# A change to a kernel

A Trainium2 kernel in raw Bass. Each change is traced through the code before it is run; then its result is given, and at the end why.

## The inputs

From the reference program:

~~~python
D_MODEL = 2048
BATCH = 1
SEQ = 256
DEPTH = 1
MIX_WIDTH = D_MODEL
DIFF_WIDTH = MIX_WIDTH // 2
MLA_WIDTH = MIX_WIDTH - DIFF_WIDTH
DH_DIFF = 64
DV_DIFF = 2 * DH_DIFF
H_DIFF = DIFF_WIDTH // DV_DIFF
QK_NOPE = 128
QK_ROPE = 64
QK_HEAD = QK_NOPE + QK_ROPE
V_MLA = 128
H_MLA = MLA_WIDTH // V_MLA
Q_LORA = 512
KV_LORA = 256
ROPE_THETA = 10000.0
D_FF = ((8 * D_MODEL + 3 * 256 - 1) // (3 * 256)) * 256
REL_BUCKETS = 32
REL_MAX_DIST = 128
Q_BLOCK = 128
EPS = 1e-6
Q_DIFF_COLS = H_DIFF * 2 * DH_DIFF
K_DIFF_COLS = H_DIFF * 2 * DH_DIFF
V_DIFF_COLS = H_DIFF * DV_DIFF
IN_COLS = Q_DIFF_COLS + K_DIFF_COLS + V_DIFF_COLS + Q_LORA + KV_LORA + QK_ROPE
MIX_WIDTH_2 = D_MODEL
GROUP_WIDTH = MIX_WIDTH_2 // 4
HEAD_DIM = 128
N_HEADS_PER_MIXER = GROUP_WIDTH // HEAD_DIM
CHUNK = 128
SHORT_CONV = 3
CONFORMER_CONV = 31
POOL_WINDOWS = (2, 4, 8, 16)
POOL_GROUP = GROUP_WIDTH // len(POOL_WINDOWS)
D_FF_2 = ((8 * D_MODEL // 3 + 255) // 256) * 256
PLE_DIM = 256
def setup_inputs(seed=0):
    out = dict(first_inputs(seed))
    for name, value in second_inputs(seed + 1).items():
        if name != "x":
            out[name + "_2"] = value
    return out
def setup_inputs(seed=0):
    import zlib
    import numpy as np
    out = dict(_drawn_inputs(seed))
    spreads = {}
    factors = {'g_norm1': 8.0,
     'g_q_diff': 8.0,
     'g_k_diff': 8.0,
     'lambda_vecs': 8.0,
     'g_subln': 24.021,
     'g_q_a': 8.0,
     'g_kv_a': 8.0,
     'g_q_mla': 8.0,
     'g_k_mla': 8.0,
     'g_norm2': 7.48,
     'sgu_ln_g_2': 49.6,
     'sgu_ln_b_2': 200.0,
     'sgu_b_2': 37.192,
     'cf_conv_b_2': 86.373,
     'cf_ln_g_2': 200.0,
     'cf_ln_b_2': 200.0,
     'norm_ple_g_2': 200.0,
     'norm_mix_g_2': 5.242,
     'pool_w_2': 3.689,
     'pool_scale_2': 8.0,
     'norm_ffn_g_2': 8.0,
     'p_2': 8.0,
     'w_ple_gate_2': 8.0,
     'w_ple_proj_2': 8.0}
    for name, (base, spread) in spreads.items():
        noise = np.random.default_rng([zlib.crc32(name.encode()), seed]).standard_normal(out[name].shape)
        drawn = base * np.exp(spread * noise) if base else spread * noise
        out[name] = __import__('jax').numpy.asarray(drawn.astype(out[name].dtype))
    for name, factor in factors.items():
        out[name] = (out[name] * factor).astype(out[name].dtype)
    return out
~~~

## The kernel

This version passes the check below. Parts that the changes do not touch are left out, as marked.

~~~python
import math
from contextlib import ExitStack
import concourse.bass as bass
import numpy as np
from concourse import mybir
F32 = mybir.dt.float32
F32R = mybir.dt.float32r
I32 = mybir.dt.int32
ALU = mybir.AluOpType
ACT = mybir.ActivationFunctionType
AX = mybir.AxisListType
P = 128
S = 256
TT = S // P
D = 2048
KT = D // P
NW = 512
PK = 2
UP = KT // PK
DFF = 5632
FFN_STEPS = DFF // NW
RAW, SPLIT = 6, 3
HEADS = 8
# ... lines 24 to 30 left out
EIGHTHS = 8
# ... lines 32 to 43 left out
AHEAD = SPLIT
GELU_C = math.sqrt(2.0 / math.pi)
CONF_TAPS, SHORT_TAPS = 31, 3
# ... lines 47 to 61 left out
def pool_matrices():
    s, t = np.arange(S)[:, None], np.arange(S)[None, :]
    out = []
    for w in POOL_WINDOWS:
        inside = ((s <= t) & (s > t - w)).astype(np.float64)
# ... lines 67 to 75 stand in the diff
        n += size
# ... lines 77 to 93 stand in the diff
LAT_TAIL = 832 - NW
def in1_piece(p):
    if p < UP * IN1_WOVEN:
        return p % IN1_WOVEN, p // IN1_WOVEN
    return p // UP, p % UP
def in1_end(r):
    return 1 + max(p for p in range(8 * UP) if in1_piece(p)[0] == r)
def in1_width(p):
# ... lines 102 to 108 stand in the diff
OUT2_PIECES = [(u, j) for first, end in ((0, 4), (4, 6), (6, 8)) for u in (0, 1) for j in range(first, end)] + \
# ... lines 110 to 117 stand in the diff
    return 4 + b % (3 if b < AUX["mix1"] else 4)
def aux_before(b):
    return next((k for k in range(b - 1, -1, -1) if aux_bank(k) == aux_bank(b)), None)
def build(nc, io):
    with ExitStack() as ctx:
        def sem(name):
            return ctx.enter_context(nc.semaphore(name))
        base = 16512
        def at(name, kb, shape, dt=F32):
            return nc.alloc_sbuf_tensor_at(name, shape, dt, offset=base + int(kb * 1024))
# ... lines 128 to 132 left out
        fm_hi = at("fm_hi", 68, [P, KT, S], F32R)
        fm_lo = at("fm_lo", 84, [P, KT, S], F32R)
        fm_t = at("fm_t", 84, [P, KT, S])
        gate = at("gate", 100, [P, D])
# ... lines 137 to 142 left out
        col_a, col_b, col_c = columns[:, 0:P], columns[:, P:P + 75], columns[:, 2 * P:2 * P + 4 * CONF_TAPS]
# ... lines 144 to 149 left out
        gain2 = at("gain2", 110.8125, [P, KT])
        shift2 = at("shift2", 110.875, [P, KT])
        unit_gain = at("unit_gain", 110.9375, [P, KT])
# ... lines 153 to 167 left out
        gate2 = at("gate2", 114, [P, D])
# ... lines 169 to 191 left out
        gate2_bias = at("gate2_bias", 122, [P, D])
# ... lines 193 to 199 left out
        mix_hi = at("mix_hi", 114, [P, KT, S], F32R)
        mix_lo = at("mix_lo", 162, [P, KT, S], F32R)
        z = at("z", 130, [P, TT, 4096])
        part = at("part", 16, [P, 2, 4, S])
# ... lines 204 to 211 left out
        sgu_rows = at("sgu_rows", 104, [P, 4, P])
        bn = at("bn", 106, [P, 8, 6])
        mean_var = at("mean_var", 106.25, [P, 8, 2])
# ... lines 215 to 224 stand in the diff
        ps = ctx.enter_context(nc.psum_tensor("ps", [P, 8, NW], F32))
        raw_landed = [sem(f"raw_landed{i}") for i in range(RAW)]
        hi_ready, lo_ready, pieces_used = sem("hi_ready"), sem("lo_ready"), sem("pieces_used")
        ada_landed = [sem(f"ada_landed{i}") for i in range(ADA)]
        ada_used, rows_ready, c_ready, ada_folded = sem("ada_used"), sem("rows_ready"), sem("c_ready"), sem("ada_folded")
        gated, h1_ready, lo_dve = sem("gated"), sem("h1_ready"), sem("lo_dve")
        unit_read, down_read = sem("unit_read"), sem("down_read")
        aux_filled, aux_drained = sem("aux_filled"), sem("aux_drained")
        stage_hi, stage_lo = sem("stage_hi"), sem("stage_lo")
        small_landed, x_landed, consts_ready = sem("small_landed"), sem("x_landed"), sem("consts_ready")
        gate_landed, bias_row_landed = [sem(f"gate_landed{i}") for i in range(ADA)], sem("bias_row_landed")
# ... lines 236 to 248 left out
        bias_used = sem("bias_used")
        tanh_done, hidden_ready, hidden_turned = sem("tanh_done"), sem("hidden_ready"), sem("hidden_turned")
        hid_hi_ready, hid_lo_ready = sem("hid_hi_ready"), sem("hid_lo_ready")
        out_landed = sem("out_landed")
        y_ready, sub_ready, sub_squared = sem("y_ready"), sem("sub_ready"), sem("sub_squared")
        pool_step, silu_step = sem("pool_step"), sem("silu_step")
        x_ready, x_cols, x_squared = sem("x_ready"), sem("x_cols"), sem("x_squared")
        block2_landed, sgu_masked, p_landed, final_landed = sem("block2_landed"), sem("sgu_masked"), sem("p_landed"), sem("final_landed")
        conf_ready, conf_padded, conf_centred = sem("conf_ready"), sem("conf_padded"), sem("conf_centred")
        sq_ready, conf_y, conf_silu = sem("sq_ready"), sem("conf_y"), sem("conf_silu")
        gelu_in, gelu_tanh, v_ready, su_ready = sem("gelu_in"), sem("gelu_tanh"), sem("v_ready"), sem("su_ready")
        short_ready, pooled_ready = sem("short_ready"), sem("pooled_ready")
# ... lines 261 to 266 stand in the diff
                for n, u in enumerate(order):
                    for j in range(UP):
                        p = FIRST[name] + n * UP + j
                        if name == "in2" and (n, j) == (0, RAW):
                            sp.wait_ge(x_cols, 4)
                            for dst, key in ((sgu_g, "sgu_ln_g_2"), (sgu_b, "sgu_ln_b_2")):
                                sp.dma_start(dst[:, :], bass.AP(io[key].tensor, 0, [[0, P], [1, NW]])).then_inc(block2_landed, 16)
                            sp.dma_start(sgu_rows[:, :, :], io["sgu_w_2"].rearrange("h t s -> t h s")).then_inc(block2_landed, 16)
                            sp.dma_start(pool_w[:, :, :], io["pool_w_2"].rearrange("g c d -> c g d")).then_inc(block2_landed, 16)
                            sp.dma_start(pool_m[:, :, :, :], io["pool_m"].rearrange("(t p) w s -> p t w s", p=P)).then_inc(block2_landed, 16)
                        piece(p, p % RAW, view, j, u)
            units("in2", io["w_in_2"], IN2_ORDER)
            for n, (u, j) in enumerate(OUT2_PIECES):
                p = FIRST["out2"] + n
# ... lines 281 to 293 stand in the diff
                sp.wait_ge(ready, n)
                sp.dma_start(out[:, t, h * 1024:(h + 1) * 1024], result[:, t, h * 1024:(h + 1) * 1024]).then_inc(out_landed, 16)
            sp.wait_ge(out_landed, 2 * TT * 16)
        def sp_ffn(sp, piece, name, g_view, u_view, d_view, between=None):
            f = FIRST[name]
            for m in range(2 * UP):
                if m == RAW and between:
                    between()
                piece(f + m, (f + m) % RAW, (g_view, u_view)[m // UP], m % UP, 0)
            with sp.Fori(0, FFN_STEPS - 1) as i:
                for m in range(24):
                    p = i * 24 + f + 16 + m
                    slot = (f + 16 + m) % RAW
                    if m < 16:
                        piece(p, slot, (g_view, u_view)[m // UP], m % UP, i + 1)
                    else:
                        d = m - 16
                        piece(p, slot, d_view, i * 2 + d % 2, d // 2)
            for d in range(8):
                p = f + 16 + 24 * (FFN_STEPS - 1) + d
                piece(p, p % RAW, d_view, (FFN_STEPS - 1) * 2 + d % 2, d // 2)
# ... lines 315 to 321 left out
        def _(sp):
            def piece(p, slot, view, j, u, width=NW):
                if not isinstance(p, int) or p >= RAW:
                    sp.wait_ge(pieces_used, p - RAW + 1)
                sp.dma_start(raw[:, slot, :, 0:width], weight_tile(view, u, j, width)).then_inc(raw_landed[slot], 16)
# ... lines 327 to 363 left out
            for h in range(HEADS):
                ada(ADA_FIRST[G_GATE] + 2 * h)
                ada(ADA_FIRST[G_GATE] + 2 * h + 1)
                if h + 2 < HEADS:
                    sp.wait_ge(bias_used, h + 1)
                    bias_load(h + 2)
            for k in range(HEADS + GATE2_RING):
                gate2_load(k)
# ... lines 372 to 384 stand in the diff
            f, o = FIRST["in2"], FIRST["out2"]
            following = [f + AHEAD + LATE]
            def his(end):
                splits(following[0], end)
                following[0] = end
            def squares_last(u):
                cols = slice(u * NW, (u + 1) * NW)
# ... lines 392 to 437 left out
            for k in range(2):
                act.wait_ge(aux_filled, AUX["pool_w"] + k + 1)
                for e in range(2):
                    g = 2 * k + e
                    last = act.activation(mix_part(3)[:, g, :], ps[:, aux_bank(AUX["pool_w"] + k), e * S:(e + 1) * S], ACT.Copy,
                                          scale=col_b[:, 48 + g:49 + g])
# ... lines 444 to 455 left out
            for k in range(2):
                act.wait_ge(aux_filled, AUX["su"] + k + 1)
                act.activation(mix_part(0)[:, 2 * k:2 * k + 2, :].rearrange("p k t -> p (k t)"), ps[:, aux_bank(AUX["su"] + k), :], ACT.Copy,
                               scale=0.5).then_inc(part_hi, 1)
# ... lines 460 to 466 left out
            act.activation(mix_part(1), part[:, 0, :, :], ACT.Copy).then_inc(part_hi, 1)
            his(o + 11)
            act.wait_ge(conf_y, 1)
            for b in range(4):
                last = act.activation(part[:, 1, b, :], conv[:, b, :], ACT.Tanh, scale=col_half[:, b:b + 1], bias=col_half[:, 4 + b:5 + b])
            last.then_inc(conf_silu, 1)
            his(o + 13)
            act.wait_ge(part_ready, 2)
# ... lines 475 to 486 stand in the diff
                    act.wait_ge(rstd_ready, 5)
                if u >= 2:
# ... lines 489 to 491 left out
                for t in range(TT):
                    if u == 3 and t == 0:
                        act.wait_ge(first_tile, 2)
                    elif u == 3:
                        act.wait_ge(pieces_used, PIECES)
# ... lines 497 to 503 left out
        def act_ffn(env, name, done, operand_while):
            act, split, splits, split_body = env
# ... lines 506 to 523 left out
            first = f + 2 * UP + AHEAD
# ... lines 525 to 531 left out
            hidden_hi(i + done + 1)
            gate_tanh(i, i * 24 + f + 24)
            split_body(i, first, 24, range(8, 20))
            hidden_hi(i + done + 2, last_hi, 0)
# ... lines 536 to 542 stand in the diff
        def _(act):
            def split(p, slot, hi_slot, rounds, width=NW):
                act.wait_ge(raw_landed[slot], rounds)
                if not isinstance(p, int) or p >= SPLIT:
                    act.wait_ge(pieces_used, p - SPLIT + 1)
                act.activation(w_hi[:, hi_slot, :, 0:width], raw[:, slot, :, 0:width], ACT.Copy).then_inc(hi_ready, 1)
            def splits(a, b, width=NW):
                for p in range(a, min(b, PIECES)):
                    split(p, p % RAW, p % SPLIT, 16 * (p // RAW + 1), width)
            def split_body(i, a, body, which):
                for m in which:
                    p = a + m
# ... lines 555 to 562 stand in the diff
                            last = act.activation(dst[:, kt, :], src, ACT.Copy, scale=scale)
                        else:
                            last = act.activation(dst[:, kt, :], src, ACT.Identity, scale=scale, bias=shift[:, kt:kt + 1])
                    last.then_inc(stage_hi, 1)
            def squares_x(before, u):
                act.wait_ge(x_cols, before + u + 1)
                cols = slice(u * NW, (u + 1) * NW)
# ... lines 570 to 572 left out
            def operand_while(p, unit_pieces, before, bank, gain, late=True, ahead=0):
                if not ahead:
                    splits(p + AHEAD, p + 2 * unit_pieces + AHEAD)
                for u in range(4):
                    squares_x(before, u)
                    following = p + (2 + u) * unit_pieces + AHEAD
                    if ahead and u == 0:
                        splits(following, following + 1)
                    if ahead and u == 3:
                        splits(p + 4 * unit_pieces + AHEAD + LATE, p + 4 * unit_pieces + AHEAD + LATE + ahead)
                    operand_hi(fm_hi, gain, 2 * u + 2, bank, 2 * u)
                    if u < 2:
                        splits(following + (ahead if u == 0 else 0), following + unit_pieces)
                    if u == 2 and late:
                        splits(p + 4 * unit_pieces + AHEAD, p + 4 * unit_pieces + AHEAD + LATE)
            def scale_second(q):
                act.activation(y[:, 0, q * NW:(q + 1) * NW], x[:, 0, q * NW:(q + 1) * NW], ACT.Copy,
                               scale=rstd[:, 0:1]).then_inc(y_scaled, 1)
# ... lines 591 to 719 left out
            for u in range(4):
                if u < 3:
                    splits(82 + 8 * u + AHEAD, 90 + 8 * u + AHEAD)
                cols = slice(u * NW, (u + 1) * NW)
                for t in range(TT):
# ... lines 725 to 738 stand in the diff
            rests(FIRST["in2"] + AHEAD, LO_MIX)
            pool.wait_ge(block2_landed, 5 * 16)
            pool.affine_select(out=sgu_rows[:, :, :], in_=sgu_rows[:, :, :], compare_op=ALU.is_ge, fill=0.0, base=0,
                               pattern=[[0, 4], [-1, P]], channel_multiplier=1).then_inc(sgu_masked, 1)
            pool.wait_ge(part_hi, 5)
# ... lines 744 to 755 stand in the diff
                half, steps = ROPE // 2, [0]
                def stepped(ins):
# ... lines 758 to 791 left out
            def rest(p, slot, hi_slot, width=NW):
                pool.wait_ge(hi_ready, p + 1)
                pool.tensor_tensor(w_lo[:, slot, :, 0:width], raw[:, slot, :, 0:width], w_hi[:, hi_slot, :, 0:width],
                                   ALU.subtract).then_inc(lo_ready, 1)
            def rests(a, b, width=NW):
                for p in range(a, min(b, PIECES)):
                    rest(p, p % RAW, p % SPLIT, width)
# ... lines 799 to 803 left out
            def ada(n):
# ... lines 805 to 808 left out
                pool.dma_start(ada_raw[:, n % ADA, :], io["w_ada"][n]).then_inc(ada_landed[n % ADA], 16)
# ... lines 810 to 813 left out
            pool.memset(unit_gain[:, :], 1.0).then_inc(consts_ready, 1)
            pool.wait_ge(pool_step, 1)
            pool.affine_select(out=ident[:, :], in_=ident[:, :], compare_op=ALU.not_equal, fill=1.0, base=0,
                               pattern=[[-1, P]], channel_multiplier=1).then_inc(consts_ready, 1)
# ... lines 818 to 823 stand in the diff
            dve, link, aux, rsqrt = env["dve"], env["link"], env["aux"], env["rsqrt"]
            mean_to_rstd, x_norm, operand_lo, copy_unit = env["mean_to_rstd"], env["x_norm"], env["operand_lo"], env["copy_unit"]
            f, o, lows = FIRST["in2"], FIRST["out2"], env["lows"]
# ... lines 827 to 971 left out
            conf = part[:, 1, :, :].rearrange("p k t -> p (k t)")
# ... lines 973 to 977 left out
            dve.scalar_tensor_tensor(mix_lo[:, 8:12, :].rearrange("p k t -> p (k t)"), conf, 0.5,
                                     mix_hi[:, 8:12, :].rearrange("p k t -> p (k t)"), ALU.mult, ALU.subtract).then_inc(part_lo, 1)
            for u in range(4):
# ... lines 981 to 990 stand in the diff
                if u:
# ... lines 992 to 1011 stand in the diff
                for t in range(TT):
                    e = emb_t[:, u % 2, t, :]
                    dve.wait_ge(emb_tanh, TT * u + t + 1)
                    link(dve.scalar_tensor_tensor(e, e, 1.0, emb[:, t, cols], ALU.add, ALU.mult))
                    if t == TT - 1:
                        dve.sem_inc(unit_read, 1)
                    dve.tensor_tensor(x[:, t, cols], x[:, t, cols], e, ALU.add).then_inc(x_cols, 1)
# ... lines 1019 to 1036 left out
        def dve_ffn(env, name, done, next_gain):
# ... lines 1038 to 1056 left out
            def add_down(m, d, end, pair=lambda d: 4 + 2 * (d % 2)):
                dve.wait_ge(pieces_used, end)
                cols = slice(d * NW, (d + 1) * NW)
                if not done:
                    for t in range(TT):
                        product = ps[:, pair(d) + t, :]
# ... lines 1063 to 1078 left out
            for d in range(4):
                add_down(i * 4 + 4 * done + d, d, i * 24 + f + 34 + 2 * d)
                if d == 1:
                    hidden_lo(i + done + 2, last_hi, last_lo, 0)
            f += 16 + 24 * (FFN_STEPS - 1)
            for d in range(4):
                m = 4 * (done + FFN_STEPS - 1) + d
# ... lines 1086 to 1093 stand in the diff
        @block.vector
        def _(dve):
            counts = {"step": 0, "aux": 0, "stage": OPERANDS["cq"], "low": LO_MIX}
            def link(ins):
                counts["step"] += 1
                ins.then_inc(step, 1)
                dve.wait_ge(step, counts["step"])
# ... lines 1101 to 1117 left out
            def norm_x():
                dve.wait_ge(sumsq_act, 5)
                link(dve.tensor_reduce(ssq[:, 0:2], x_sq.rearrange("p (t u) -> p t u", t=TT), AX.X, ALU.add))
                mean_to_rstd(2, D)
                dve.sem_inc(rstd_ready, 1)
                for q in range(4):
                    dve.tensor_scalar(y[:, 1, q * NW:(q + 1) * NW], x[:, 1, q * NW:(q + 1) * NW], rstd[:, 1:2], None,
                                      ALU.mult).then_inc(y_ready, 1)
# ... lines 1126 to 1133 left out
            def operand_lo(hi, lo, gain, banks, start=0):
                for k in range(start, banks):
                    bank = aux()
                    counts["stage"] += 1
                    dve.wait_ge(stage_hi, counts["stage"])
                    for kt in (2 * k, 2 * k + 1):
                        last = dve.scalar_tensor_tensor(lo[:, kt, :], bank[:, kt % 2 * S:(kt % 2 + 1) * S], gain[:, kt:kt + 1],
                                                        hi[:, kt, :], ALU.mult, ALU.subtract)
                    last.then_inc(stage_lo, 1)
                    dve.wait_ge(stage_lo, counts["stage"])
                    dve.sem_inc(aux_drained, 1)
            def h2_lo(k):
                bank = aux()
                counts["stage"] += 1
                dve.wait_ge(stage_hi, counts["stage"])
                if k >= 4:
                    dve.wait_ge(stage_lo, counts["stage"] - 4)
                for kt in (2 * k, 2 * k + 1):
                    last = dve.tensor_scalar(stage[:, k % 4, kt % 2 * S:(kt % 2 + 1) * S], bank[:, kt % 2 * S:(kt % 2 + 1) * S],
                                             gain2[:, kt:kt + 1], shift2[:, kt:kt + 1], ALU.mult, ALU.add)
                link(last)
                dve.sem_inc(aux_drained, 1)
                dve.tensor_tensor(fm_lo[:, 2 * k:2 * k + 2, :].rearrange("p k t -> p (k t)"), stage[:, k % 4, :],
                                  fm_hi[:, 2 * k:2 * k + 2, :].rearrange("p k t -> p (k t)"), ALU.subtract).then_inc(stage_lo, 1)
            def rest(p):
                slot, width = p % RAW, in1_width(p) if p < FIRST["q_b"] else NW
                dve.wait_ge(hi_ready, p + 1)
                dve.tensor_tensor(w_lo[:, slot, :, 0:width], raw[:, slot, :, 0:width], w_hi[:, p % SPLIT, :, 0:width],
                                  ALU.subtract).then_inc(lo_dve, 1)
# ... lines 1163 to 1171 left out
            def lows(end):
                for p in range(counts["low"], end):
                    rest(p)
                counts["low"] = max(counts["low"], end)
                if end == LO_POOL:
                    counts["low"] = LO_PLE
# ... lines 1178 to 1389 left out
            for s in range(2 * HEADS + 2):
# ... lines 1391 to 1410 left out
                if s in (13, 14):
                    t = s - 13
                    v = y[:, t, 0:1024].rearrange("p (h d) -> p h d", d=VW)
# ... lines 1414 to 1429 stand in the diff
                        gate2_piece(HEADS + k // 3)
# ... lines 1431 to 1436 stand in the diff
                        if t == 0:
                            dve.wait_ge(first_tile, 1)
                        else:
                            dve.wait_ge(pieces_used, end)
                        dve.tensor_tensor(evac2[:, t, :], ps[:, 2 * ((15 + u) % 2) + t, :], gate[:, cols], ALU.mult).then_inc(last_gated, 1)
                        dve.wait_ge(last_gated, t + 1)
                        dve.tensor_tensor(x[:, t, cols], x[:, t, cols], evac2[:, t, :], ALU.add).then_inc(x_ready, 1)
                    dve.wait_ge(x_ready, 5)
                    dve.sem_inc(unit_read, 1)
                    continue
                dve.wait_ge(pieces_used, end)
                for t in range(TT):
                    last = dve.tensor_tensor(evac2[:, t, :], ps[:, 2 * ((15 + u) % 2) + t, :], gate[:, u * NW:(u + 1) * NW], ALU.mult)
                last.then_inc(unit_read, 1)
                dve.wait_ge(unit_read, 16 + u)
                for t in range(TT):
# ... lines 1453 to 1472 stand in the diff
            pe, fill, turn_tiles, turn_y, product, unit, unit_by_tiles = (env[k] for k in ("pe", "fill", "turn_tiles", "turn_y", "product", "unit", "unit_by_tiles"))
            f = FIRST["in2"]
            def z_unit(n, part=None):
                if n == 0:
# ... lines 1477 to 1485 stand in the diff
                return lambda kt, t: tile[:, t, kt * P:(kt + 1) * P]
            def column_sums(tile):
# ... lines 1488 to 1490 left out
                last.then_inc(aux_filled, 1)
# ... lines 1492 to 1525 left out
            for t in range(TT):
# ... lines 1527 to 1530 left out
                last.then_inc(aux_filled, 1)
# ... lines 1532 to 1534 left out
            turn_tiles(2, token_tiles(work[:, 0, :].rearrange("p (t n) -> p t n", t=TT)))
            pe.wait_ge(su_ready, 1)
            turn_tiles(2, token_tiles(work[:, 1, :].rearrange("p (t n) -> p t n", t=TT)))
# ... lines 1538 to 1544 stand in the diff
            out_part(0, 2, range(4, 8))
            pe.wait_ge(unit_read, N_OUT1 + 8)
            turn_tiles(2, token_tiles(z[:, :, 1536:2048]))
# ... lines 1548 to 1556 left out
            env["turn_x"](4, 0)
            out_part(2, 18, range(4, 16))
# ... lines 1559 to 1591 stand in the diff
                pe.wait_ge(hidden_ready, n)
                for k in range(4):
# ... lines 1594 to 1597 left out
            def down(m, p, like, ds=range(4)):
                for d in ds:
                    pe.wait_ge(down_read, LEAD + m + d - 1)
# ... lines 1601 to 1622 left out
            pe.wait_ge(hid_lo_ready, done + FFN_STEPS)
            for d in range(4):
                if d >= 2:
                    pe.wait_ge(down_read, LEAD + m + d - 1)
                    env["turn_x"](8 if done else 0, d - 2)
# ... lines 1628 to 1635 stand in the diff
            def fill():
                b = counts["aux"]
                counts["aux"] += 1
# ... lines 1639 to 1642 left out
            def turn_tiles(banks, src, start=0):
                for k in range(start, banks):
                    bank = fill()
                    for e in range(2):
                        for t in range(TT):
                            last = pe.transpose(bank[:, e * S + t * P:e * S + (t + 1) * P], src(2 * k + e, t), ident[:, :])
                    last.then_inc(aux_filled, 1)
            def turn_y(n, start=0, banks=8):
                def src(kt, t):
                    if t == 0 and kt % 4 == 0:
                        pe.wait_ge(y_scaled, 4 * (n - 1) + kt // 4 + 1)
                        pe.wait_ge(y_ready, 4 * (n - 1) + kt // 4 + 1)
                    return y[:, t, kt * P:(kt + 1) * P]
                turn_tiles(banks, src, start)
            def product(hi, lo, kts, p, banks, width=NW, like=None, operand_after=None, mixers=False, part=None, tiles=range(TT)):
                like = p if like is None else like
                for kt in part or range(kts):
                    piece = like + kt // PK
# ... lines 1661 to 1663 left out
                    if kt % PK == 0:
                        if operand_after is not None:
                            pe.wait_ge(stage_lo, operand_after + kt // 2 + 1)
                        by_dve, count = low_count(piece)
# ... lines 1668 to 1676 left out
            def unit(r, hi, lo, kts, p, width=NW, operand_after=None, mixers=False, part=None):
                if r >= 2 and (part is None or part.start == 0):
                    pe.wait_ge(unit_read, r - 1)
                product(hi, lo, kts, p, (ps[:, 2 * (r % 2), :], ps[:, 2 * (r % 2) + 1, :]), width, None, operand_after, mixers, part)
            def unit_by_tiles(r, hi, lo, p, late):
                early = KT - PK * late
                unit(r, hi, lo, KT, p, part=range(0, early))
                banks = (ps[:, 2 * (r % 2), :], ps[:, 2 * (r % 2) + 1, :])
                product(hi, lo, KT, p, banks, part=range(early, KT), tiles=(0,)).then_inc(first_tile, 1)
                product(hi, lo, KT, p, banks, part=range(early, KT), tiles=(1,))
            def ada(n):
# ... lines 1688 to 1699 left out
                for q in range(4):
                    kt = 4 * m + q if group < EIGHTHS else m
# ... lines 1702 to 1711 left out
            def turn_columns(group):
                pe.wait_ge(rows_ready, group + 1)
                bank = fill()
                rows = mod_rows[:, group % 4, :] if group < G_SHIFT2 else half_rows[:, group - G_SHIFT2, :]
# ... lines 1716 to 1724 stand in the diff
                for q in range(4):
                    bank = fill()
                    pe.matmul(bank, ones[32 * q:32 * q + 1, :], row[32 * q:32 * q + 1, :], start=True, stop=True)\
                      .then_inc(aux_filled, 1)
            def turn_x(before, u):
# ... lines 1730 to 1733 left out
            def in1(p):
                r, j = in1_piece(p)
                bank, width = IN1_BANKS[r], in1_width(p)
                product(fm_hi, fm_lo, KT, p - j, (ps[:, bank, :], ps[:, bank + 1, :]), width, operand_after=OPERANDS["h1"],
                        part=range(PK * j, PK * j + PK))
# ... lines 1739 to 1879 left out
            for u in range(4):
                if u == 3:
                    unit_by_tiles(15 + u, fm_hi, fm_lo, FIRST["out1"] + UP * u, SPLIT)
                    continue
# ... lines 1884 to 1890 stand in the diff
WEIGHTS = ("w_in", "w_q_b", "w_kv_b", "w_out", "w_gate", "w_up", "w_down", "w_in_2", "w_out_2", "w_gate_2", "w_up_2", "w_down_2",
           "w_ple_proj_2", "w_ple_gate_2")
# ... lines 1893 to 1899 left out
    for first, end, part in ADA_GROUPS:
# ... lines 1901 to 1940 left out
    arrays, io, given = {}, {}, {}
# ... lines 1942 to 1949 left out
        io[name] = nc.dram_tensor(f"in_{name}", a.shape, F32, kind="ExternalInput").ap()
# ... lines 1951 to 1954 left out
~~~

## The check

Each version is built for the chip and then run in the instruction-level simulator with its race detector on. The run must end, and the outputs must be finite and agree with the reference within bounds. A version can fail by a data race, a semaphore race, a deadlock, NaN or inf, wrong values, a read of memory that it has not written, or a refusal by the build. The simulator fills memory that was never written with NaN and refuses most reads of bytes that still belong to an earlier tile.

## Change 1, to the kernel above

~~~diff
--- before.py
+++ after.py
@@ -67,9 +67,9 @@
         out.append(inside / np.minimum(t + 1, w) - (s == t))
     return np.stack(out, axis=1).astype(np.float32)
 def stages():
-    sizes = (("in1", 8 * UP), ("q_b", 3 * 2), ("kv_b", 4), ("out1", 4 * UP),
+    sizes = (("in1", 8 * UP), ("q_b", 3 * 2), ("kv_b", 4), ("out1", 4 * UP), ("ple_p", 4),
              ("ffn1", FFN_STEPS * (2 * UP + 4 * 2)), ("in2", 8 * UP), ("out2", 4 * UP),
-             ("ffn2", FFN_STEPS * (2 * UP + 4 * 2)), ("ple_p", 4), ("ple_g", 4 * UP))
+             ("ffn2", FFN_STEPS * (2 * UP + 4 * 2)), ("ple_g", 4 * UP))
     first, n = {}, 0
     for name, size in sizes:
         first[name] = n
@@ -77,17 +77,16 @@
     return first, n
 FIRST, PIECES = stages()
 LO_DVE = FIRST["ffn1"] + UP
-LO_MIX, LO_POOL, LO_PLE = FIRST["in2"] + 6, FIRST["ffn2"] + UP, FIRST["ple_p"]
+LO_MIX, LO_POOL, LO_PLE = FIRST["in2"] + 6, FIRST["ffn2"] + UP, FIRST["ple_g"] + 6
+LOW_RANGES = ((FIRST["ple_p"], True), (FIRST["ffn1"], False), (LO_DVE, True), (LO_MIX, False), (LO_POOL, True), (LO_PLE, False),
+              (PIECES, True))
 def low_count(p):
-    if p < LO_DVE:
-        return True, p + 1
-    if p < LO_MIX:
-        return False, p + 1 - LO_DVE
-    if p < LO_POOL:
-        return True, LO_DVE + p + 1 - LO_MIX
-    if p < LO_PLE:
-        return False, LO_MIX - LO_DVE + p + 1 - LO_POOL
-    return True, LO_DVE + LO_POOL - LO_MIX + p + 1 - LO_PLE
+    start, counts = 0, {True: 0, False: 0}
+    for end, by_dve in LOW_RANGES:
+        if p < end:
+            return by_dve, counts[by_dve] + p + 1 - start
+        counts[by_dve] += end - start
+        start = end
 IN1_ORDER = (6, 7, 0, 1, 2, 3, 4, 5)
 IN1_WOVEN = 3
 IN1_BANKS = (0, 2, 4, 2, 0, 2, 0, 2)
@@ -102,7 +101,8 @@
     return LAT_TAIL if in1_piece(p)[0] == 1 else NW
 IN2_ORDER = (5, 6, 7, 0, 1, 2, 4, 3)
 N_SMALL = 3
-N_OUT1, N_OUT2 = 19, 31
+N_OUT1, N_OUT2 = 23, 35
+N_PLE = 19
 MIX_ORDER = (3, 0, 1, 2)
 LATE, LATE_TILES = 1, 4
 MIX_TILES = [4 * g + k for g in MIX_ORDER for k in range(4)]
@@ -110,8 +110,8 @@
     [(u, j) for u in (2, 3) for j in range(UP)]
 OUT2_ENDS = (14, 16, 24, 32)
 LEAD = 4
-AUX = {"cols": (2, 9, 10, 11, 12, 13, 14, 15, 19, 20), "cq": 16, "ckv": 18, "mix1": 21, "gate": 29, "h2": 33, "gate2": 41, "in2": 45, "conf": 53, "pool": 56, "pool_w": 58, "su": 64, "ffn2": 70, "p": 78, "ple": 79}
-OPERANDS = {"h1": 0, "cq": 8, "ckv": 10, "mix1": 11, "h2": 19}
+AUX = {"cols": (2, 9, 10, 11, 12, 13, 14, 15, 19, 20), "cq": 16, "ckv": 18, "mix1": 21, "gate": 29, "p": 33, "gate2": (34, 35, 40, 41), "h2": (36, 37, 38, 39, 42, 43, 44, 45), "in2": 46, "conf": 54, "pool": 57, "pool_w": 59, "su": 65, "ffn2": 71, "ple": 79}
+OPERANDS = {"h1": 0, "cq": 8, "ckv": 10, "mix1": 11, "p": 19, "h2": 20, "in2": 28, "ffn2": 36, "ple": 44}
 def aux_bank(b):
     if b in AUX["cols"][:EIGHTHS]:
         return 6
@@ -215,10 +215,12 @@
         pool_m = at("pool_m", 197, [P, TT, 4, S])
         sgu_wt = at("sgu_wt", 186.75, [P, 4, P])
         pool_w = at("pool_w", 205, [P, 4, P])
-        p_rows = at("p_rows", 198, [P, TT, S])
-        p_hi = at("p_hi", 200, [P, 2, S], F32R)
-        p_lo = at("p_lo", 202, [P, 2, S], F32R)
-        emb = at("emb", 130, [P, TT, D])
+        p_rows = at("p_rows", 201, [P, TT, S])
+        p_hi = at("p_hi", 203, [P, 2, S], F32R)
+        p_lo = at("p_lo", 205, [P, 2, S], F32R)
+        emb_first = at("emb_first", 162, [P, TT, D])
+        emb = at("emb", 178, [P, TT, D])
+        emb_kept = nc.dram_tensor("emb_kept", (P, TT, D), F32, kind="Internal").ap()
         emb_t = at("emb_t", 146, [P, 2, TT, NW])
         final_g = at("final_g", 100, [P, D])
         result = at("result", 154, [P, TT, D])
@@ -261,6 +263,7 @@
         part_ready, part_hi, part_lo = sem("part_ready"), sem("part_hi"), sem("part_lo")
         tap_done, emb_tanh = sem("tap_done"), sem("emb_tanh")
         last_act, last_dve, first_tile, last_gated = sem("last_act"), sem("last_dve"), sem("first_tile"), sem("last_gated")
+        emb_spilled, emb_landed = sem("emb_spilled"), sem("emb_landed")
         block = ctx.enter_context(nc.Block())
         def sp_block2(sp, piece):
             def units(name, view, order):
@@ -281,13 +284,10 @@
                 piece(p, p % RAW, io["w_out_2"], MIX_TILES[j * PK] // PK, u)
             def before_ffn2():
                 sp.wait_ge(x_cols, 8)
-                sp.dma_start(p_rows[:, :, :], io["p_2"].rearrange("b (t p) c -> p (b t) c", p=P)
-                             if len(io["p_2"].shape) == 3 else io["p_2"].rearrange("(t p) c -> p t c", p=P)).then_inc(p_landed, 16)
+                sp.wait_ge(emb_spilled, 16)
+                sp.dma_start(emb[:, :, :], emb_kept).then_inc(emb_landed, 16)
                 sp.dma_start(final_g[:, :], bass.AP(io["final_norm_g_2"].tensor, 0, [[0, P], [1, D]])).then_inc(final_landed, 16)
             sp_ffn(sp, piece, "ffn2", io["w_gate_2"], io["w_up_2"], io["w_down_2"], before_ffn2)
-            for u in range(4):
-                p = FIRST["ple_p"] + u
-                piece(p, p % RAW, io["w_ple_proj_2"], 0, u)
             units("ple_g", io["w_ple_gate_2"], range(4))
             out = io["out"].rearrange("b (t p) d -> p (b t) d", p=P)
             for t, h, ready, n in ((1, 0, last_dve, 1), (0, 0, last_act, 1), (1, 1, last_dve, 2), (0, 1, last_dve, 3)):
@@ -372,13 +372,22 @@
                 if k == GATE2_RING:
                     sp.wait_ge(ada_used, ada_steps(ADA_PIECES))
                     sp.dma_start(gate[:, :], bass.AP(io["b_ada"].tensor, 2 * D, [[0, P], [1, D]])).then_inc(bias_row_landed, 16)
+            sp.wait_ge(bias_used, HEADS)
+            sp.dma_start(p_rows[:, :, :], io["p_2"].rearrange("b (t p) c -> p (b t) c", p=P)
+                         if len(io["p_2"].shape) == 3 else io["p_2"].rearrange("(t p) c -> p t c", p=P)).then_inc(p_landed, 16)
             for m in range(RAW, 4 * UP):
                 weights(FIRST["out1"] + m)
                 if m % 3 == 0 and 9 <= m <= 21:
                     gate2_load(HEADS + m // 3)
             sp.wait_ge(gate2_used, KT)
             sp.dma_start(gate2_bias[:, :], bass.AP(io["b_ada"].tensor, 5 * D, [[0, P], [1, D]])).then_inc(bias_row_landed, 16)
-            sp_ffn(sp, piece, "ffn1", io["w_gate"], io["w_up"], io["w_down"])
+            for u in range(4):
+                p = FIRST["ple_p"] + u
+                piece(p, p % RAW, io["w_ple_proj_2"], 0, u)
+            def keep_embedding():
+                sp.wait_ge(unit_read, N_PLE + 4)
+                sp.dma_start(emb_kept, emb_first[:, :, :]).then_inc(emb_spilled, 16)
+            sp_ffn(sp, piece, "ffn1", io["w_gate"], io["w_up"], io["w_down"], keep_embedding)
             sp_block2(sp, piece)
         def act_block2(env, operand_hi, squares_x, operand_while):
             act, split, splits, split_body = env
@@ -475,12 +484,10 @@
             act.activation(mix_part(2), part[:, 1, :, :], ACT.Copy, scale=0.5).then_inc(part_hi, 1)
             his(o + 2 * UP + AHEAD)
             operand_while(FIRST["out2"], UP, 4, AUX["ffn2"], col_b[:, 0:16], ahead=1)
-            operand_hi(p_hi, unit_gain, 1, AUX["p"])
             act_ffn(env, "ffn2", FFN_STEPS, operand_while)
-            splits(FIRST["ple_p"] + AHEAD, FIRST["ple_g"] + AHEAD)
             g = FIRST["ple_g"]
             for u in range(4):
-                splits(g + UP * u + AHEAD, g + UP * (u + 1) + AHEAD)
+                splits(g + UP * u + AHEAD + (LATE if u == 0 else 0), g + UP * (u + 1) + AHEAD)
                 if u < 3:
                     act.wait_ge(pieces_used, g + UP * (u + 1))
                 if u == 0:
@@ -536,7 +543,7 @@
             split_body(i, first, 24, range(20, 24))
             p = f + 16 + 24 * (FFN_STEPS - 1)
             if done:
-                operand_while(p, 2, 8, AUX["ple"], col_b[:, 16:32], False)
+                operand_while(p, 2, 8, AUX["ple"], col_b[:, 16:32])
             else:
                 operand_while(p, 2, 0, AUX["in2"], col_a[:, 112:128])
         @block.scalar
@@ -555,8 +562,9 @@
                     split(i * body + p, p % RAW, p % SPLIT, i * (16 * (body // RAW)) + 16 * (p // RAW + 1))
             def operand_hi(dst, gain, banks, first_bank, start=0, shift=None):
                 for k in range(start, banks):
-                    act.wait_ge(aux_filled, first_bank + k + 1)
-                    bank = ps[:, aux_bank(first_bank + k), :]
+                    b = first_bank + k if isinstance(first_bank, int) else first_bank[k]
+                    act.wait_ge(aux_filled, b + 1)
+                    bank = ps[:, aux_bank(b), :]
                     for kt in (2 * k, 2 * k + 1):
                         src, scale = bank[:, kt % 2 * S:(kt % 2 + 1) * S], gain[:, kt:kt + 1]
                         if shift is None:
@@ -725,14 +733,36 @@
                     act.wait_ge(x_ready, u + 1 + (t if u == 3 else 0))
                     last = act.activation(y[:, t, cols], x[:, t, cols], ACT.Square, accum_out=x_sq[:, 4 * t + u:4 * t + u + 1])
                 last.then_inc(sumsq_act, 1)
+                if u == 1:
+                    operand_hi(p_hi, unit_gain, 1, AUX["p"])
+            def embedding_unit(u):
+                act.wait_ge(pieces_used, FIRST["ple_p"] + u + 1)
+                act.wait_ge(unit_read, N_PLE + u)
+                for t in range(TT):
+                    last = act.activation(emb_first[:, t, u * NW:(u + 1) * NW], ps[:, 2 * ((N_PLE + u) % 2) + t, :], ACT.Copy, scale=0.5)
+                last.then_inc(unit_read, 1)
+            f = FIRST["ffn1"]
+            embedding_unit(0)
+            splits(FIRST["ple_p"] + AHEAD, f)
+            splits(f, f + 1)
             act.wait_ge(rstd_ready, 2)
             scale_second(0)
             scale_second(1)
-            operand_hi(fm_hi, gain2, 4, AUX["h2"], shift=shift2)
+            embedding_unit(1)
+            operand_hi(fm_hi, gain2, 2, AUX["h2"], shift=shift2)
+            splits(f + 1, f + 2)
+            embedding_unit(2)
             scale_second(2)
+            operand_hi(fm_hi, gain2, 3, AUX["h2"], 2, shift2)
+            embedding_unit(3)
+            splits(f + 2, f + 3)
+            operand_hi(fm_hi, gain2, 4, AUX["h2"], 3, shift2)
             scale_second(3)
-            splits(FIRST["ffn1"] + AHEAD, FIRST["ffn1"] + 2 * AHEAD)
-            operand_hi(fm_hi, gain2, 8, AUX["h2"], 4, shift2)
+            splits(f + AHEAD, f + AHEAD + 1)
+            operand_hi(fm_hi, gain2, 6, AUX["h2"], 4, shift2)
+            splits(f + AHEAD + 1, f + AHEAD + 2)
+            operand_hi(fm_hi, gain2, 8, AUX["h2"], 6, shift2)
+            splits(f + AHEAD + 2, f + 2 * AHEAD)
             act_ffn(act_ffn_env, "ffn1", 0, operand_while)
             act_block2(act_ffn_env, operand_hi, squares_x, operand_while)
         def pool_block2(pool, rests, rest_loop):
@@ -744,12 +774,13 @@
             pool.wait_ge(part_lo, 2)
             pool.tensor_tensor(mix_lo[:, 4:8, :], part[:, 0, :, :], mix_hi[:, 4:8, :], ALU.subtract).then_inc(part_lo, 1)
             pool_ffn(rests, rest_loop, "ffn2", LO_POOL - FIRST["ffn2"])
+            rests(FIRST["ple_g"] + AHEAD, LO_PLE)
         def pool_ffn(rests, rest_loop, name, first):
             f = FIRST[name]
             rests(f + first, f + 16 + AHEAD)
             rest_loop(f + 16 + AHEAD, FFN_STEPS - 1, 24)
             p = f + 16 + 24 * (FFN_STEPS - 1)
-            rests(p + AHEAD, min(p + UP + AHEAD, LO_PLE) if name == "ffn2" else p + UP + AHEAD)
+            rests(p + AHEAD, p + UP + AHEAD)
         @block.gpsimd
         def _(pool):
             def mla_operands():
@@ -818,6 +849,7 @@
             for n in range(ADA, ADA_FIRST[G_GATE]):
                 ada(n)
             mla_operands()
+            rests(FIRST["ple_p"], FIRST["ffn1"])
             pool_ffn(rests, rest_loop, "ffn1", LO_DVE - FIRST["ffn1"])
             pool_block2(pool, rests, rest_loop)
         def dve_block2(env):
@@ -981,10 +1013,10 @@
                 lows(o + OUT2_ENDS[u] + 2)
                 dve.wait_ge(pieces_used, o + OUT2_ENDS[u])
                 for t in range(TT):
-                    last = dve.tensor_tensor(x[:, t, u * NW:(u + 1) * NW], ps[:, 2 * ((27 + u) % 2) + t, :],
+                    last = dve.tensor_tensor(x[:, t, u * NW:(u + 1) * NW], ps[:, 2 * ((N_OUT2 - 4 + u) % 2) + t, :],
                                              x[:, t, u * NW:(u + 1) * NW], ALU.add)
                 last.then_inc(unit_read, 1)
-                dve.wait_ge(unit_read, 28 + u)
+                dve.wait_ge(unit_read, N_OUT2 - 3 + u)
                 dve.sem_inc(x_cols, 1)
                 if u == 1:
                     lows(o + OUT2_ENDS[1] + AHEAD + 1)
@@ -992,20 +1024,13 @@
                     operand_lo(fm_hi, fm_lo, col_b[:, 0:16], 2 * u, 2 * u - 2)
             lows(FIRST["ffn2"] + AHEAD + 2)
             operand_lo(fm_hi, fm_lo, col_b[:, 0:16], 8, 6)
-            operand_lo(p_hi, p_lo, unit_gain, 1)
             lows(FIRST["ffn2"] + 6)
             x_norm(2)
             lows(LO_POOL)
             dve_ffn(env, "ffn2", FFN_STEPS, col_b[:, 16:32])
-            for u in range(4):
-                lows(LO_PLE + u + AHEAD)
-                dve.wait_ge(pieces_used, FIRST["ple_p"] + u + 1)
-                for t in range(TT):
-                    last = dve.tensor_scalar(emb[:, t, u * NW:(u + 1) * NW], ps[:, 2 * ((N_OUT2 + u) % 2) + t, :], 0.5, None, ALU.mult)
-                last.then_inc(unit_read, 1)
-            lows(FIRST["ple_g"] + AHEAD)
             x_norm(3)
             dve.wait_ge(final_landed, 16)
+            dve.wait_ge(emb_landed, 16)
             for u in range(4):
                 cols = slice(u * NW, (u + 1) * NW)
                 lows(min(FIRST["ple_g"] + UP * (u + 1) + AHEAD, PIECES))
@@ -1086,8 +1111,6 @@
                 add_down(m, d, f + 2 * d + 2, lambda d: 2 * ((d + 1) % 2))
                 dve.wait_ge(down_read, LEAD + m + 1)
                 dve.sem_inc(x_cols, 1)
-                if done and d >= 2:
-                    env["lows"](LO_PLE + 2 * d - 3)
                 if d:
                     env["operand_lo"](fm_hi, fm_lo, next_gain, 2 * d, 2 * d - 2)
             env["operand_lo"](fm_hi, fm_lo, next_gain, 8, 6)
@@ -1414,16 +1437,16 @@
                     dve.tensor_tensor(v, v, spread(8 * t, VW), ALU.mult).then_inc(sub_ready, 1)
             operand_lo(fm_hi, fm_lo, gsub, 8)
             following = FIRST["out1"] + AHEAD
-            def add_gate(row, bias_row, landed):
+            def add_gate(row, bias_row, landed, parts=range(4)):
                 dve.wait_ge(bias_row_landed, landed)
-                for q in range(4):
+                for q in parts:
                     bank = aux()
                     dve.tensor_tensor(row[:, q * NW:(q + 1) * NW], bank, bias_row[:, q * NW:(q + 1) * NW], ALU.add)\
                        .then_inc(aux_drained, 1)
                 dve.wait_ge(aux_drained, counts["aux"])
             for u in range(4):
                 end = FIRST["out1"] + UP * (u + 1)
-                for p in range(following, min(end + AHEAD, FIRST["ffn1"])):
+                for p in range(following, min(end + AHEAD, FIRST["ple_p"])):
                     rest(p)
                     k = p - FIRST["out1"] - AHEAD
                     if k % 3 == 2 and HEADS + k // 3 < KT:
@@ -1431,6 +1454,8 @@
                 following = end + AHEAD
                 if u == 0:
                     add_gate(gate, gate, 16)
+                if u == 2:
+                    operand_lo(p_hi, p_lo, unit_gain, 1)
                 if u == 3:
                     cols = slice(u * NW, (u + 1) * NW)
                     for t in range(TT):
@@ -1453,20 +1478,22 @@
                     last = dve.tensor_tensor(x[:, t, u * NW:(u + 1) * NW], x[:, t, u * NW:(u + 1) * NW], evac2[:, t, :], ALU.add)
                 last.then_inc(x_ready, 1)
                 dve.wait_ge(x_ready, u + 1)
+            norm_x()
+            add_gate(gate2, gate2_bias, 32, range(0, 2))
+            h2_lo(0)
             rest(FIRST["ffn1"])
-            norm_x()
-            h2_lo(0)
-            for k in range(1, AHEAD):
+            h2_lo(1)
+            rest(FIRST["ffn1"] + 1)
+            h2_lo(2)
+            h2_lo(3)
+            rest(FIRST["ffn1"] + 2)
+            add_gate(gate2, gate2_bias, 32, range(2, 4))
+            for k in range(4, UP):
+                if k % 2 == 0:
+                    rest(FIRST["ffn1"] + AHEAD + k // 2 - 2)
+                h2_lo(k)
+            for k in range(AHEAD + 2, UP):
                 rest(FIRST["ffn1"] + k)
-                h2_lo(k)
-            h2_lo(AHEAD)
-            for k in range(AHEAD, 2 * AHEAD):
-                rest(FIRST["ffn1"] + k)
-            for k in range(AHEAD + 1, UP):
-                h2_lo(k)
-                if k >= UP - 2:
-                    rest(FIRST["ffn1"] + k)
-            add_gate(gate2, gate2_bias, 32)
             dve_ffn(env, "ffn1", 0, col_a[:, 112:128])
             dve_block2(env)
         def pe_block2(env, counts):
@@ -1477,9 +1504,9 @@
                     pe.wait_ge(down_read, LEAD + 4 * FFN_STEPS - 1)
                     b = 2 * (N_OUT1 % 2)
                     banks = (ps[:, b, :], ps[:, b + 1, :])
-                    product(fm_hi, fm_lo, KT, f, banks, operand_after=27, part=range(LATE_TILES))
+                    product(fm_hi, fm_lo, KT, f, banks, operand_after=OPERANDS["in2"], part=range(LATE_TILES))
                     env["turn_x"](0, 3)
-                    product(fm_hi, fm_lo, KT, f, banks, operand_after=27, part=range(LATE_TILES, KT))
+                    product(fm_hi, fm_lo, KT, f, banks, operand_after=OPERANDS["in2"], part=range(LATE_TILES, KT))
                     return
                 unit(N_OUT1 + n, fm_hi, fm_lo, KT, f + UP * n, part=part)
             def token_tiles(tile):
@@ -1538,7 +1565,7 @@
             z_unit(7, range(8, KT))
             o = FIRST["out2"]
             def out_part(u, first, part):
-                unit(27 + u, mix_hi, mix_lo, KT, o + first - part.start // PK, mixers=True, part=part)
+                unit(N_OUT2 - 4 + u, mix_hi, mix_lo, KT, o + first - part.start // PK, mixers=True, part=part)
             out_part(0, 0, range(0, 4))
             pe.wait_ge(tap_done, 4 * CONF_TAPS)
             column_sums(conv)
@@ -1559,33 +1586,27 @@
             env["turn_x"](4, 1)
             out_part(3, 24, range(0, 16))
             env["turn_x"](4, 2)
-            pe_ffn(env, "ffn2", FFN_STEPS, N_OUT2, AUX["ple"], 35)
-            for u in range(4):
-                unit(N_OUT2 + u, p_hi, p_lo, 2, FIRST["ple_p"] + u, operand_after=43 if u == 0 else None)
-            for u in range(4):
-                if u == 3:
-                    unit_by_tiles(N_OUT2 + 4 + u, fm_hi, fm_lo, FIRST["ple_g"] + UP * u, SPLIT)
-                    continue
-                unit(N_OUT2 + 4 + u, fm_hi, fm_lo, KT, FIRST["ple_g"] + UP * u, operand_after=44 if u == 0 else None)
+            pe_ffn(env, "ffn2", FFN_STEPS, N_OUT2, AUX["ple"], OPERANDS["ffn2"])
+            g, after = FIRST["ple_g"], OPERANDS["ple"]
+            pe.wait_ge(down_read, LEAD + 2 * 4 * FFN_STEPS - 1)
+            unit(N_OUT2, fm_hi, fm_lo, KT, g, operand_after=after, part=range(LATE_TILES))
+            env["turn_x"](8, 3)
+            unit(N_OUT2, fm_hi, fm_lo, KT, g, operand_after=after, part=range(LATE_TILES, KT))
+            for u in range(1, 3):
+                unit(N_OUT2 + u, fm_hi, fm_lo, KT, g + UP * u)
+            unit_by_tiles(N_OUT2 + 3, fm_hi, fm_lo, g + UP * 3, SPLIT)
         def pe_ffn(env, name, done, units, aux_before, operand_after):
             pe, product = env["pe"], env["product"]
             f = FIRST[name]
             def gate_first():
-                banks, early = (ps[:, 0, :], ps[:, 1, :]), range(LATE_TILES if done else 6)
+                banks, early = (ps[:, 0, :], ps[:, 1, :]), range(LATE_TILES)
                 pe.wait_ge(unit_read, units)
-                if not done:
-                    product(fm_hi, fm_lo, KT, f, banks, NW, f, operand_after, part=range(0, 2))
-                    env["turn_y"](2, 2, 4)
-                product(fm_hi, fm_lo, KT, f, banks, NW, f, operand_after, part=early if done else range(2, 6))
+                product(fm_hi, fm_lo, KT, f, banks, NW, f, operand_after, part=early)
                 if done:
                     env["turn_x"](4, 3)
-                    pe.wait_ge(p_landed, 16)
-                    env["turn_tiles"](1, lambda kt, t: p_rows[:, t, kt * P:(kt + 1) * P])
                 else:
                     env["turn_y"](2, 4, 8)
                 product(fm_hi, fm_lo, KT, f, banks, NW, f, operand_after, part=range(early.stop, KT))
-                if not done:
-                    env["sum_gate2"]()
             def up(p, like):
                 product(fm_hi, fm_lo, KT, p, (ps[:, 2, :], ps[:, 3, :]), NW, like)
             def turn_hidden(n, bank=4):
@@ -1628,8 +1649,6 @@
                 b = 2 * ((d + 1) % 2)
                 product(last_hi, last_lo, 4, p + 2 * d, (ps[:, b, :], ps[:, b + 1, :]), NW, p + 2 * d)
             env["turn_x"](8 if done else 0, 2)
-            if done:
-                env["turn_x"](8, 3)
         @block.tensor
         def _(pe):
             counts = {"aux": 0}
@@ -1716,9 +1735,9 @@
                 for b in range(4):
                     last = pe.transpose(bank[:, b * P:(b + 1) * P], rows[:, b * P:(b + 1) * P], ident[:, :])
                 last.then_inc(aux_filled, 1)
-            def sum_gate2():
+            def sum_gate2(parts):
                 pe.wait_ge(gate2_used, KT)
-                for q in range(4):
+                for q in parts:
                     bank = fill()
                     pe.matmul(bank, ones[:, :], gate2[:, q * NW:(q + 1) * NW], start=True, stop=True).then_inc(aux_filled, 1)
             def spread_gate(row):
@@ -1884,7 +1903,19 @@
                 unit(15 + u, fm_hi, fm_lo, KT, FIRST["out1"] + UP * u, operand_after=OPERANDS["mix1"] if u == 0 else None)
                 if u == 0:
                     spread_gate(gate_rows)
+                if u == 1:
+                    pe.wait_ge(p_landed, 16)
+                    turn_tiles(1, lambda kt, t: p_rows[:, t, kt * P:(kt + 1) * P])
+            def embedding_unit(u):
+                unit(N_PLE + u, p_hi, p_lo, 2, FIRST["ple_p"] + u, operand_after=OPERANDS["p"] if u == 0 else None)
+            embedding_unit(0)
+            embedding_unit(1)
+            sum_gate2(range(0, 2))
             turn_y(2, 0, 2)
+            embedding_unit(2)
+            embedding_unit(3)
+            turn_y(2, 2, 4)
+            sum_gate2(range(2, 4))
             pe_ffn(pe_env, "ffn1", 0, N_OUT1, AUX["in2"], OPERANDS["h2"])
             pe_block2(pe_env, counts)
 CONSTANTS = {"pool_m": pool_matrices}
~~~

### Trace

1. Hunks in order.
 - `stages`: "ple_p" (4 pieces) moves ahead of "ffn1". `LOW_RANGES`/`low_count`: new split of low halves between DVE and Pool.
 - `N_OUT1, N_OUT2 = 23, 35`, `N_PLE = 19`, new `AUX` and `OPERANDS`.
 - Buffers: `p_rows` 201, `p_hi` 203, `p_lo` 205, `emb_first` 162, `emb` 178, DRAM `emb_kept`; semaphores `emb_spilled`, `emb_landed`.
 - SP: `p_rows` load moves before out1, ple_p pieces before ffn1, spill in `keep_embedding`, reload in `before_ffn2`.
 - ACT: `p_hi` during out1, `embedding_unit`, rearranged h2 and splits, `late` for ffn2.
 - Pool: rests of ple_p and of six ple_g pieces.
 - DVE: `p_lo`, split `add_gate`, rearranged `h2_lo`, no embedding evacuation.
 - PE: p transposes, embedding units, split `sum_gate2`, ple_g units now counted from `N_OUT2` instead of `N_OUT2 + 4`.

2. Piece numbers: in1 64, q_b 6, kv_b 4, so out1 = 74, ple_p = 106, ffn1 = 110. The kept ACT loop `splits(82 + 8 * u + AHEAD, 90 + 8 * u + AHEAD)` ends at 109, so 106–108 are split there. Then 109, 110 and onward follow in order up to `f + 2 * AHEAD`. No gap.

3. Low counts: below 106 DVE, 106–109 Pool, 110–117 DVE, 118 to `LO_MIX` Pool. DVE count at 110 is 106 + 1, matching its real increments; Pool's first four are ple_p, from `rests(FIRST["ple_p"], FIRST["ffn1"])`. At the end Pool reaches ple_g + 3 after ffn2, then `rests(FIRST["ple_g"] + AHEAD, LO_PLE)` to + 6; DVE resumes at `LO_PLE`. Every piece has one producer.

4. Aux order on PE: gate 29–32, p 33, `sum_gate2` 34–35, `turn_y` 36–37, 38–39, `sum_gate2` 40–41, `turn_y` 42–45, in2 46. The AUX tuples agree. DVE drains 33, 34–35, h2_lo 0–3, 40–41, h2_lo 4–7: the same order. Stage counts: p is the 20th, h2 starts at 20, in2 28, ffn2 36, ple 44. All agree.

5. Units: unit 19 uses banks 2, 3 after `unit_read` 18, which follows the read of unit 17. Unit 20 uses 0, 1 after 19, set once out1's last unit is read. ACT waits `N_PLE + u` and raises 20 to 23 one at a time, so its increments are ordered after DVE's. ffn1 waits 23. out2 units 31–34 leave 35, and `N_OUT2 - 3 + u` = 32 + u is right.

6. Could unit 36 overwrite banks 0, 1 before the last down product is read, since `unit_read` 35 is already true? Before it, unit 35's second part waits `stage_lo` up to 44 + 8, which DVE raises only in `operand_lo(..., 8, 6)` after `add_down` d = 3. For banks 2, 3, the wait is `LEAD + 2 * 4 * FFN_STEPS - 1` = 91; d = 2 gives 4 + 86 + 1 = 91. Both pairs are protected.

7. Deadlock run at the ffn1 seam. ACT's split 109 needs `pieces_used` 107, 110 needs 108, 111 needs 109, 112 needs 110: embedding units 0–3. PE units 2 and 3 need ACT evacuations 0 and 1, already done by then. Fill 38 (bank 6) needs drain of 34; 40 needs h2_lo(0); 44 needs add_gate 40. DVE reaches each without PE's later work. Split 113 needs piece 110, whose operands are stages 21–22 and rest(110). The chain proceeds. SP's `gate2_used` wait is met at DVE piece 100, before ACT needs 106. Whether `bias_used` reaches `HEADS` lies in left-out lines.

8. p buffers: `p_landed` precedes the transposes, ACT writes `p_hi`, DVE writes `p_lo`, units wait `stage_lo` 20. `pool_m` (197–205) and `pool_w` (205–207) reload over these bytes only after `x_cols` 4, far behind the embedding matmuls. Earlier tenants of 201–207 are left out. The end, 207 KiB + 16512 bytes, is below 224 KiB.

9. DRAM: `emb_kept` is written with `emb_spilled`, and SP waits 16 before the reload; DVE waits `emb_landed` before reading `emb`. The reload is also behind `x_cols` 8, so `sgu_wt` (186.75–188.75) is finished with. That direction is ordered.

10. Question: what orders the spill's SBUF read against the next writer of 162–178? `emb_first` is 2 × 2048 × 4 = 16 KiB at 162. `mix_lo` is [P, 16, 256], also 16 KiB at 162: identical bytes. The spill is issued at m = 6 of ffn1, `sp.dma_start(emb_kept, emb_first[:, :, :]).then_inc(emb_spilled, 16)`. Block 2 writes `mix_lo[:, 4:8, :]` on Pool and `mix_lo[:, 8:12, :]` on DVE. The only wait on `emb_spilled` is in `before_ffn2`, which sits after all out2 pieces, hence after `mix_lo` was written and used. The semaphore is new, so unchanged left-out lines cannot name it.

11. Does something else close step 10? Weight DMAs follow on the same SP queue and their `raw_landed` counts reach those writers through ACT and PE. The Trainium skill's DMA page says a later descriptor's completion on one engine's queue means an earlier one has finished reading, which would protect the bytes on silicon where both transfers use the same 16 engines. The same page says completion is not FIFO per issuing engine, and that the ordering a kernel author has is the completion semaphore. A detector that follows semaphores has no edge from the spill to the `mix_lo` writes. In simulated time the spill ends long before, so values would likely be right; only the missing edge remains.

12. Remaining places: ffn2's `late` split gives ple_g + 3, and ACT resumes at `g + AHEAD + LATE`; PE now runs `LATE_TILES` before `turn_x(8, 3)`, so pieces 0 and 1 free the slots. `result` (154–170) meets neither `emb` nor a live `emb_first`. Operands of the ACT copies and the Pool subtracts are SBUF or PSUM as each engine allows.

13. Counters, banks and piece order hold. The one printed hole is the spill read of `emb_first` against block 2's `mix_lo` writes, with `emb_spilled` awaited too late. The forecast is a data race, with the same-queue read order as the main reason it could still pass.

Verdict before the run: it fails with a data race (chance of passing: 42 in 100).

### Result

The version passed the check. It also gave the right result on a Trainium2 chip.

## Why change 1 passed

A near version failed with a semaphore race:

~~~text
SemaphoreRace: Activation (I-1849) increments semaphore 120:unit_read from 19 to 20 and is not ordered after PE (I-8405)'s wait for it >= 19, which can be met by DVE (I-4613) (incremented it to 19) and also by this update: on hardware the wait may pass after either.
~~~

From that version to this one:

~~~diff
--- before.py
+++ after.py
@@ -738,4 +738,5 @@
             def embedding_unit(u):
                 act.wait_ge(pieces_used, FIRST["ple_p"] + u + 1)
+                act.wait_ge(unit_read, N_PLE + u)
                 for t in range(TT):
                     last = act.activation(emb_first[:, t, u * NW:(u + 1) * NW], ps[:, 2 * ((N_PLE + u) % 2) + t, :], ACT.Copy, scale=0.5)
@@ -1591,5 +1592,5 @@
             unit(N_OUT2, fm_hi, fm_lo, KT, g, operand_after=after, part=range(LATE_TILES))
             env["turn_x"](8, 3)
-            unit(N_OUT2, fm_hi, fm_lo, KT, g + LATE_TILES // PK, operand_after=after + LATE_TILES // PK, part=range(LATE_TILES, KT))
+            unit(N_OUT2, fm_hi, fm_lo, KT, g, operand_after=after, part=range(LATE_TILES, KT))
             for u in range(1, 3):
                 unit(N_OUT2 + u, fm_hi, fm_lo, KT, g + UP * u)
~~~

The tight place is `unit_read`, which two engines raise. PE's `unit` waits `unit_read >= r - 1`: unit 20 (`embedding_unit(1)`, banks 0 and 1) needs 19, meaning DVE has read unit 18. ACT raises the count after copying unit 19.

The near version lacked `act.wait_ge(unit_read, N_PLE + u)`. ACT's printed waits on this path are `x_ready` 5 and `pieces_used`; DVE raises `unit_read` to 19 only after its own `dve.wait_ge(x_ready, 5)`, so nothing put ACT's increment after DVE's. By the message, PE's wait for 19 could be met by DVE's update or by ACT's. Met by ACT's, the wait would pass without DVE's update. By the printed code the bytes of banks 0 and 1 were not at risk: DVE's reads of unit 18 end before the add that raises `x_ready` to 5, which ACT had already awaited. The fault is the ambiguous count itself. With the wait, ACT's first increment can only be 19 to 20. The later ones run 20 to 23 in turn, and `pe_ffn` waits 23. The rule: an increment that a wait does not count, but that could meet the wait in place of a counted one, must be ordered after that wait or after the increments that the wait counted.

The near version also differed at the first ple_g unit. `piece = like + kt // PK` and `operand_after + kt // 2 + 1` already include `kt`, so its shifted arguments added 2 twice. At kt 14 it would await 44 + 2 + 7 + 1 = 54, while the printed stages end at 52: likely a hang, not run by itself.

The trace in hindsight. Step 11 went wrong in its conclusion, and step 13 built on it; what step 10 states about the bytes and `emb_spilled` holds. Step 11 cited the rule that likely decides and set it aside: on one SDMA engine's queue, a later descriptor's completion means an earlier one has finished reading. The spill `sp.dma_start(emb_kept, emb_first[:, :, :])` only reads SBUF. Later weight pieces are issued on the same SP queue, and ACT awaits them through `act.wait_ge(raw_landed[slot], rounds)` before block 2's parts exist. Pool's and DVE's `mix_lo` writes subtract `mix_hi` parts that ACT makes after those waits. Both sides of the spill have 128 partitions, so k = 16; `raw` has them too, and the source in `weight_tile` is not printed.

The step assumed that the detector sees semaphore edges only. It passed, so it likely credits the queue's read order; no message states this. The skill page's warning against relying on a queue concerns a DMA reading what an earlier one writes.

Step 5 was right, and named the property that the near version lacked. Step 7 has a small slip that changes nothing: piece 110 covers kt 0 and 1, so it awaits stage 21 alone, and stage 22 belongs to piece 111.

To carry over. When a second engine joins a shared counter, check that each of its increments is ordered after every wait that does not count it, or after the increments that such a wait counted; a wait of its own on the count is one way. For a DMA that only reads a buffer, count later completions awaited on the same queue and engines before calling the buffer's reuse unordered.
